# A change to a kernel

A Trainium2 kernel in raw Bass. Each change is traced through the code before it is run; then its result is given, and at the end why.

## The inputs

From the reference program:

~~~python
D_MODEL = 1024
BATCH = 1
SEQ = 512
DEPTH = 1
CHUNK = 64
Q_BLOCK = 128
N_MEM = 256
EPS = 1e-6
SB_HD = 128
SB_HEADS = D_MODEL // SB_HD
SB_W = SB_HEADS * SB_HD
ML_HEADS = 4
ML_HD = D_MODEL // ML_HEADS
ML_W = ML_HEADS * ML_HD
X_HEADS = 4
X_HD = D_MODEL // X_HEADS
X_W = X_HEADS * X_HD
CONV_W = 4
D_FF = 4 * D_MODEL
N_BRANCH = 3
IN_SIZES = (SB_W, SB_W, SB_W, ML_W, ML_W, ML_W, ML_W, ML_HEADS, ML_HEADS, X_W, N_BRANCH * D_MODEL)
IN_SPLITS = tuple(int(v) for v in np.cumsum(IN_SIZES)[:-1])
N_IN = int(sum(IN_SIZES))
GRID_W = 64
CTX_LEN = 256
N_BRANCH_2 = 4
MIX_WIDTH = D_MODEL // N_BRANCH_2
POOL_WINDOWS = (2, 4, 8, 16)
POOL_GROUPS = len(POOL_WINDOWS)
FNET_GROUPS = 4
HYENA_ORDER = 2
HYENA_BANDS = 16
HYENA_POS_DIM = 1 + 2 * HYENA_BANDS
HYENA_FILTER_HIDDEN = 64
HYENA_DECAY_TARGET = 1e-2
HYENA_FAST_DECAY = 0.3
HYENA_SLOW_DECAY = 1.5
HYENA_DECAY_SHIFT = 0.05
SHORT_CONV = 3
NA_HEAD_DIM = 64
NA_HEADS = MIX_WIDTH // NA_HEAD_DIM
NA_WIN_H = 8
def setup_inputs(seed=0):
    out = dict(first_inputs(seed))
    for name, value in second_inputs(seed + 1).items():
        if name != "x":
            out[name + "_2"] = value
    return out
def setup_inputs(seed=0):
    import zlib
    import numpy as np
    out = dict(_drawn_inputs(seed))
    spreads = {}
    factors = {'g_mix': 4.226,
     'b_gate': 8.0,
     'conv_b': 64.0,
     'ml_norm_g': 8.0,
     'g_mem': 8.0,
     'q_norm_g': 8.0,
     'k_norm_g': 8.0,
     'g_mlp': 3.335,
     'ctx_2': 6.533,
     'c_ctx_2': 3.08,
     'b_mod_2': 8.0,
     'norm1_g_2': 8.0,
     'norm2_g_2': 40.668,
     'pool_scale_2': 59.437,
     'hyena_conv_b_2': 29.659,
     'hyena_filt_w1_2': 6.187,
     'hyena_filt_b1_2': 8.0,
     'hyena_filt_w2_2': 5.972,
     'hyena_filt_b2_2': 8.0,
     'hyena_filt_w3_2': 5.218,
     'hyena_filt_b3_2': 39.774,
     'hyena_freq_2': 8.0,
     'na_rpb_2': 200.0,
     'ffn_conv_b_2': 200.0,
     'final_norm_g_2': 25.722}
    for name, (base, spread) in spreads.items():
        noise = np.random.default_rng([zlib.crc32(name.encode()), seed]).standard_normal(out[name].shape)
        drawn = base * np.exp(spread * noise) if base else spread * noise
        out[name] = jnp.asarray(drawn.astype(out[name].dtype))
    for name, factor in factors.items():
        out[name] = (out[name] * factor).astype(out[name].dtype)
    return out
~~~

## The kernel

This version passes the check below. Parts that the changes do not touch are left out, as marked.

~~~python
from contextlib import ExitStack
import numpy as np
import concourse.bass as bass
from concourse import mybir
F32 = mybir.dt.float32
F32R = mybir.dt.float32r
ALU = mybir.AluOpType
ACT = mybir.ActivationFunctionType
AX = mybir.AxisListType.X
P = 128
D = 1024
KT = D // P
S = 512
TT = S // P
M = 256
MT = M // P
EPS = 1e-6
SB_HEADS, SB_HD = 8, 128
ML_HEADS, ML_HD = 4, 256
X_HEADS, X_HD = 4, 256
FF_TILES = 4 * D // P
MIX = 256
GATES2 = 4
NA_HEADS, NA_HD = 4, 64
GRID = 64
# ... lines 26 to 30 left out
SLOTS = 4
# ... lines 32 to 37 left out
COL_AT, NCOLS = {}, 0
for _name, _n in COLS:
    COL_AT[_name] = NCOLS
# ... lines 41 to 72 left out
        self.prog, self.n, self.chunks = prog, n, chunks
        self.bodies, self.per, self.base, self.marks, self.heads = {}, {}, {}, {}, {}
class Engine:
    def __init__(self, prog, sem):
        self.prog, self.steps, self.counter = prog, [], Counter(sem)
    def do(self, emit, *waits, counter=None):
# ... lines 79 to 81 left out
        for w in waits:
# ... lines 83 to 86 left out
        if loop:
            waits = [w for w in waits if isinstance(w, Last) or w.loop is loop]
        def step(e, j):
            newest = {}
            for w in waits:
# ... lines 92 to 115 left out
        self.loop, self.marks, self.chunk = None, {}, 0
# ... lines 117 to 124 left out
    def mark(self, name, event):
        (self.loop.marks if self.loop else self.marks)[name] = event
        return event
    def last(self, name):
        if self.loop is None:
            return Last(self.marks.get(name))
        if name in self.loop.marks:
            return Last(self.loop.marks[name])
        return Last(self.marks.get(name), pending=self.loop, name=name)
# ... lines 134 to 137 left out
        first = self.chunk
        describe()
        assert self.chunk == first + chunks and chunks % SLOTS == 0
        self.chunk = first + chunks * n
# ... lines 142 to 145 left out
        for engine, body in loop.bodies.items():
# ... lines 147 to 161 left out
class Machine:
    def __init__(self, nc, total_chunks, stream):
        self.nc, self.prog, self.total, self.stream, self.loaded = nc, Program(), total_chunks, stream, 0
# ... lines 165 to 167 left out
        self.raw_in = [Counter(sem(f"raw_in{s}"), 16) for s in range(SLOTS)]
        self.hi_split, self.lo_split, self.used = (Counter(sem(n)) for n in ("hi_split", "lo_split", "chunk_used"))
        self.base = -(-nc.sbuf_base // 32) * 32 if isinstance(nc.sbuf_base, int) else 16896
        at = self.place
        self.raw = [at(f"raw{s}", 4 * s, [P, CHUNK]) for s in range(SLOTS)]
        self.whi = [at(f"whi{s}", 16 + 4 * s, [P, CHUNK], F32R) for s in range(SLOTS)]
        self.wlo = [at(f"wlo{s}", 32 + 4 * s, [P, CHUNK], F32R) for s in range(SLOTS)]
        self.bank = [nc.alloc_psum_tensor(f"bank{b}", [P, 512], F32) for b in range(8)]
    def place(self, name, kib, shape, dtype=F32):
        return self.nc.alloc_sbuf_tensor_at(name, shape, dtype, offset=self.base + int(kib * 1024))
# ... lines 178 to 182 left out
        raw = Event(self.raw_in[slot], 16 * (c // SLOTS + 1), loop, 16 * loop.chunks // SLOTS if loop else None)
        self.act.do(lambda e, j: e.activation(self.whi[slot][:], self.raw[slot][:], ACT.Copy),
                    raw, self.chunk_event(self.used, c - SLOTS), counter=self.hi_split)
    def take(self, matmuls, *waits):
        c, slot = self.prog.chunk, self.prog.chunk % SLOTS
        self.prog.chunk += 1
        if self.prog.loop or c + LEAD < self.total:
            self.split_high(c + LEAD)
        return self.pe.do(lambda e, j: matmuls(e, j, self.whi[slot], self.wlo[slot]),
                          self.chunk_event(self.lo_split, c), *waits, counter=self.used)
# ... lines 193 to 202 left out
    def load_chunks(self, upto):
        first, upto = self.loaded, min(upto, self.total)
        while self.loaded < min(SLOTS, upto) or (self.loaded < upto and self.loaded % SLOTS):
            c, s = self.loaded, self.loaded % SLOTS
            def one(e, _, c=c, s=s):
                if c >= SLOTS:
                    e.wait_ge(self.lo_split.sem, c - SLOTS + 1)
                e.dma_start(self.raw[s][:], self.stream[c]).then_inc(self.raw_in[s].sem, 16)
# ... lines 211 to 213 left out
        if rounds > 0:
            def many(e, _, first=self.loaded, rounds=rounds):
                with e.Fori(0, rounds) as j:
                    for s in range(SLOTS):
                        e.wait_ge(self.lo_split.sem, j * SLOTS + (first - SLOTS + s + 1))
                        e.dma_start(self.raw[s][:], self.stream[j * SLOTS + (first + s)]).then_inc(self.raw_in[s].sem, 16)
            self.sp.steps.append(many)
            self.loaded += rounds * SLOTS
        while self.loaded < upto:
            c, s = self.loaded, self.loaded % SLOTS
            def one(e, _, c=c, s=s):
                e.wait_ge(self.lo_split.sem, c - SLOTS + 1)
                e.dma_start(self.raw[s][:], self.stream[c]).then_inc(self.raw_in[s].sem, 16)
            self.sp.steps.append(one)
            self.loaded += 1
    def fetch(self, name, dst, src, *waits):
        self.load_chunks(self.prog.chunk + SLOTS)
        return self.sp.do(lambda e, j: e.dma_start(dst, src), *waits, counter=Counter(self.nc.alloc_semaphore(name), 16))
    def bank_free(self, b):
        return self.prog.last(f"bank{b} free")
    def free_bank(self, b, event):
        self.prog.mark(f"bank{b} free", event)
    def product_tile(self, b, hi, lo, *waits, kts=KT, cols=S, at=0, n=None):
        def mm(e, j, whi, wlo):
            out = self.bank[b][:, 0:cols]
            for k in range(kts):
                w = slice(k * P, (k + 1) * P)
                e.matmul(out, whi[:, w], hi[:, k, 0:cols], start=(k == 0), stop=False)
                e.matmul(out, whi[:, w], lo[:, k, 0:cols], start=False, stop=False)
                i = e.matmul(out, wlo[:, w], hi[:, k, 0:cols], start=False, stop=(k == kts - 1))
            return i
        return self.take(mm, self.bank_free(b), *waits)
    def product_rows(self, banks, hi, lo, k0, nk, width, total_k, *waits):
        def mm(e, j, whi, wlo):
            for t, b in enumerate(banks):
                tok = slice(t * P, (t + 1) * P)
                out = self.bank[b][:, 0:width]
                for n in range(nk):
                    k, w = k0 + n, slice(n * width, (n + 1) * width)
                    e.matmul(out, hi[:, k, tok], whi[:, w], start=(k == 0), stop=False)
                    e.matmul(out, lo[:, k, tok], whi[:, w], start=False, stop=False)
                    i = e.matmul(out, hi[:, k, tok], wlo[:, w], start=False, stop=(k == total_k - 1))
            return i
        if k0 == 0:
            waits = (*waits, *(self.bank_free(b) for b in banks))
        return self.take(mm, *waits)
    def split(self, hi, lo, src, *waits):
        a = self.act.do(lambda e, j: e.activation(hi(j), src(j), ACT.Copy), *waits)
        return self.dve.do(lambda e, j: e.tensor_tensor(lo(j), src(j), hi(j).bitcast(F32), ALU.subtract), a)
def program(nc, t):
# ... lines 264 to 266 left out
    prog, last, mark, place, bank = m.prog, m.prog.last, m.prog.mark, m.place, m.bank
    consts = place("consts", 48, [P, len(CONSTS), P])
    cols = place("cols", 53.5, [P, NCOLS])
    small = place("small", 55, [P, 256])
    C = {n: consts[:, i, :] for i, n in enumerate(CONSTS)}
    ident, ones = C["ident"], C["ones"]
    epsc = small[:, 255:256]
    def col(name, i=0):
# ... lines 275 to 282 stand in the diff
    got_x = m.fetch("in_x", x0[:], t["xT"])
    m.start_stream()
    eps_set = dve.do(lambda e, j: e.memset(epsc, EPS))
    def norm(src, n, hi, lo, gain, shift, sq, r, *ready):
# ... lines 287 to 297 left out
        for k in range(KT):
# ... lines 299 to 304 left out
            if shift is not None:
# ... lines 306 to 311 stand in the diff
        return Event(act.counter, act.counter.n)
    def pe_now():
        return Event(pe.counter, pe.counter.n)
    def used_now():
        return Event(m.used, m.used.n)
    sq = [place(f"sqa{i}", 120 + 2 * i, [P, S]) for i in range(2)]
    norm(x0, S, hhi, hlo, lambda k: col("g_mix", k), None, sq, place("ra", 124, [P, S]), got_x)
    h_ready = dve_now()
# ... lines 320 to 322 left out
    yhi, ylo = place("sb_yhi", 104, [P, KT, S], F32R), place("sb_ylo", 120, [P, KT, S], F32R)
# ... lines 324 to 327 left out
    def tiles_to(dst, scale, hi, lo, base=0, cols_=S, count=SLOTS):
        for u in range(count):
            b = prog.chunk % 4
            w = m.product_tile(b, hi, lo, h_ready, cols=cols_)
            ev = act.do(lambda e, j, u=u, b=b: e.activation(dst[:, j * SLOTS + (u + base), 0:cols_], bank[b][:, 0:cols_], ACT.Copy, scale=scale), w)
            m.free_bank(b, ev)
# ... lines 334 to 337 left out
        for tt in range(toks):
# ... lines 339 to 341 left out
    prog.loop_of(2, SLOTS, lambda: tiles_to(k_, 1.0, hhi, hlo))
    prog.loop_of(2, SLOTS, lambda: rows_to(hhi, hlo, 512, TT, lambda tt, ps, w: act.do(
# ... lines 344 to 349 stand in the diff
        return slice(CUT[c], CUT[c + 1])
    def diag(c):
        return slice(CUT[c], CUT[c] + P)
    def sb_head():
        ks = dve.do(lambda e, j: e.tensor_copy(kst[:], k_[:, j, :]), sb_in, last("sb kst read"))
        vs = dve.do(lambda e, j: e.tensor_copy(vst[:], v[:, :, bass.ds(j * P, P)]), sb_in, last("sb vst read"))
        for c in range(TT):
# ... lines 357 to 362 stand in the diff
        a = act.do(lambda e, j: e.activation(tmp[:], tmp[:], ACT.Ln, bias=1.0), a)
# ... lines 364 to 369 left out
        for c in range(TT):
# ... lines 371 to 377 left out
            r = pe.do(sums, s2)
# ... lines 379 to 392 stand in the diff
                b = prog.chunk % 4
                w = m.product_tile(b, hhi, hlo, h_ready)
                g = act.do(lambda e, j, b=b, half=half: e.activation(sig[half][:], bank[b][:], ACT.Sigmoid, bias=bias(j * 2 + half)),
                           w, last(f"sig{half} read"))
# ... lines 397 to 435 stand in the diff
            w = m.product_tile(b, hhi, hlo, h_ready)
# ... lines 437 to 444 left out
            a = act.do(lambda e, j, p=p: e.activation(csig[:], acc[p][:], ACT.Sigmoid), x, last("csig read"))
# ... lines 446 to 489 stand in the diff
    rden = small[:, 52:56]
    def ml_head():
# ... lines 492 to 495 left out
        for c in range(TT):
            def scores(e, j, c=c):
                for k in range(2):
                    i = e.matmul(bank[4 + c][:, 0:S - P * c], kst2[:, k, c * P:(c + 1) * P], mq[:, j * 2 + k, c * P:S],
                                 start=(k == 0), stop=(k == 1))
# ... lines 501 to 506 stand in the diff
            a = act.do(lambda e, j, c=c: e.activation(wgt[:, diag(c)], dg[:, c, :], ACT.Exp, bias=small[:, bass.ds(j + c * 4, 1)]),
                       d, ac, last("wgt read"))
            if c < TT - 1:
                a = act.do(lambda e, j, c=c: e.activation(wgt[:, CUT[c] + P:CUT[c + 1]], bank[3][:, (c + 1) * P:S], ACT.Exp,
                                                          bias=small[:, bass.ds(j + c * 4, 1)]))
# ... lines 512 to 517 left out
        for i in range(TT):
            def sums(e, j, i=i):
                for c in range(i + 1):
                    at = CUT[c] + (i - c) * P
# ... lines 522 to 538 stand in the diff
    def ml_out():
        for i in range(TT):
            x = dve.do(lambda e, j, i=i: e.tensor_scalar(hst[:, i, :], hm[:, j, i, :], small[:, bass.ds(j + (32 + i * 4), 1)], None, ALU.mult),
                       rms, last("hst turned"))
        for c in range(2):
# ... lines 544 to 549 left out
                                                                ALU.mult, ALU.mult), tr, v_read, last(f"row{c} read"))
            m.free_bank(4 + c, y)
# ... lines 552 to 558 stand in the diff
    xk = place("x_k", 128, [P, KT, M])
    xv = place("x_v", 136, [P, MT, D])
# ... lines 561 to 566 stand in the diff
    xpt = place("x_pt", 190, [P, MT, S])
    xr = place("x_r", 194, [P, S])
# ... lines 569 to 572 left out
    def mem_tiles(dst, hi, lo, ready, scale=None):
# ... lines 574 to 578 left out
    def mem_rows():
        for k0 in range(0, KT, 2):
            w = m.product_rows([0, 1], memhi, memlo, k0, 2, 512, KT, mem_ready)
# ... lines 582 to 600 stand in the diff
        for k in range(2):
# ... lines 602 to 617 stand in the diff
        qs = dve.do(lambda e, j: e.tensor_copy(xqst[:], xq[:, bass.ds(j * 2, 2), :]), rq_set, last("xqst read"))
        vs = dve.do(lambda e, j: e.tensor_copy(xvst[:], xv[:, :, bass.ds(j * X_HD, X_HD)]), last("xvst read"))
        for tt in range(TT):
# ... lines 621 to 623 left out
                return i
# ... lines 625 to 630 stand in the diff
            a = act.do(lambda e, j, tt=tt: e.activation(xp[:, tt, :], bank[4 + tt][:, 0:M], ACT.Exp, bias=nb[:, tt:tt + 1],
                                                        scale=small[:, bass.ds(j * 4 + (68 + tt), 1)], accum_out=rsum[:, tt:tt + 1]), x, last("xp read"))
# ... lines 633 to 635 left out
        for tt in range(TT):
            x2 = dve.do(lambda e, j, tt=tt: e.tensor_scalar(xp[:, tt, :], xp[:, tt, :], rinv[:, tt:tt + 1], None, ALU.mult), x)
        for mt in range(MT):
# ... lines 639 to 642 left out
            tr = pe.do(turn, x2, m.bank_free(4 + mt))
# ... lines 644 to 649 stand in the diff
                    i = e.matmul(bank[6 + c][:], xvst[:, mt, c * P:(c + 1) * P], xpt[:, mt, :], start=(mt == 0), stop=(mt == MT - 1))
                return i
            y = pe.do(out, a, vs, m.bank_free(6 + c))
# ... lines 653 to 660 stand in the diff
        def body():
            m.split(lambda j: hi[:, j, :], lambda j: lo[:, j, :], lambda j: src[:, j, :], *waits)
# ... lines 663 to 666 left out
    def add_tiles(hi, lo, ready, *waits):
        for u in range(SLOTS):
            b = prog.chunk % 4
            w = m.product_tile(b, hi, lo, ready)
            m.free_bank(b, dve.do(lambda e, j, u=u, b=b: e.tensor_tensor(resid[:, j * SLOTS + u, :], bank[b][:], resid[:, j * SLOTS + u, :], ALU.add),
                                  w, *waits))
# ... lines 673 to 676 left out
    h_ready = dve_now()
# ... lines 678 to 690 left out
    def down(hi, lo, nk, ready, finish):
        for n in range(nk // 2):
            def mm(e, j, whi, wlo, n=n):
                for o in range(4):
                    for kk in range(2):
                        k, w = 2 * n + kk, slice((kk * 4 + o) * P, (kk * 4 + o + 1) * P)
                        e.matmul(bank[o][:], whi[:, w], hi[:, k, :], start=(k == 0), stop=False)
                        e.matmul(bank[o][:], whi[:, w], lo[:, k, :], start=False, stop=False)
                        i = e.matmul(bank[o][:], wlo[:, w], hi[:, k, :], start=False, stop=(k == nk - 1))
                return i
# ... lines 701 to 703 left out
    for half in range(2):
        free = used_now()
        prog.loop_of(HALF // SLOTS, SLOTS, lambda: up_tiles(h_ready, free))
        u_ready = dve_now()
# ... lines 708 to 735 stand in the diff
    SH1, SC1, G1, SH2, SC2, G2 = range(0, 48, 8)
    for at, which, gain, scale in ((0, 0, "norm1_g", SC1), (8, 1, "norm1_g", SC1), (16, 0, "norm2_g", SC2)):
# ... lines 738 to 754 left out
    def sine(dst, ps, bias, *waits):
        f = cols[0:64, COL_AT["freq"]:COL_AT["freq"] + 1]
        x = dve.do(lambda e, j: e.tensor_scalar(fa[:], ps, bias, f, ALU.add, ALU.mult), *waits)
# ... lines 758 to 769 left out
    for tt in range(TT):
        for half in range(2):
# ... lines 772 to 779 left out
        for half in range(2):
# ... lines 781 to 795 left out
    for tt in range(TT):
# ... lines 797 to 805 left out
            def mm(e, j, whi, wlo, n=n):
                for f in range(2):
                    for k in range(TT):
                        w = slice((f * TT + k) * P, (f * TT + k + 1) * P)
                        e.matmul(bank[2 * n + f][:], whi[:, w], hi[:, k, :], start=(k == 0), stop=False)
                        e.matmul(bank[2 * n + f][:], whi[:, w], lo[:, k, :], start=False, stop=False)
                        i = e.matmul(bank[2 * n + f][:], wlo[:, w], hi[:, k, :], start=False, stop=(k == TT - 1))
                return i
# ... lines 814 to 832 left out
        m.free_bank(b, act.do(lambda e, j, i=i, b=b: e.activation(kctx[:, i, :], bank[b][:, 0:M], ACT.Copy), w))
    for k0 in (0, 4):
        w = m.product_rows([0, 1], chi, clo, k0, 4, MIX, KT, ctx_ready)
    for tt in range(MT):
        m.free_bank(tt, act.do(lambda e, j, tt=tt: e.activation(vctx[:, tt, :], bank[tt][:, 0:MIX], ACT.Copy), w))
# ... lines 838 to 840 left out
    h_ready = dve_now()
# ... lines 842 to 848 left out
        m.free_bank(b, act.do(lambda e, j, i=i, b=b: e.activation(pj[:, i, :], bank[b][:], ACT.Copy), w))
    for k0 in (0, 4):
        w = m.product_rows([0, 1, 2, 3], hhi, hlo, k0, 4, MIX, KT, h_ready)
    for tt in range(TT):
        m.free_bank(tt, act.do(lambda e, j, tt=tt: e.activation(nv[:, tt, :], bank[tt][:, 0:MIX], ACT.Copy), w))
# ... lines 854 to 893 left out
    for tt in range(TT):
# ... lines 895 to 899 left out
    def positions(sets, ready):
        for s, parts in enumerate(sets):
            for n in range(2):
                def mm(e, j, whi, wlo, s=s, n=n, parts=parts):
                    for i in range(2):
                        for kk in range(2):
                            w = slice(kk * 512, (kk + 1) * 512)
                            vhi, vlo = parts(2 * n + kk, i)
                            e.matmul(bank[i][:], vhi, whi[:, w], start=(s == 0 and n == 0 and kk == 0), stop=False)
                            e.matmul(bank[i][:], vlo, whi[:, w], start=False, stop=False)
                            ins = e.matmul(bank[i][:], vhi, wlo[:, w], start=False, stop=(s == 1 and n == 1 and kk == 1))
                    return ins
# ... lines 912 to 920 left out
        m.free_bank(i, m.split(lambda j, i=i: yhi2[:, 2 + i, :], lambda j, i=i: ylo2[:, 2 + i, :], lambda j, i=i: bank[i][:], w))
    fnet_done = used_now()
    hpad = place("hy_pad", 203, [P, S + 2])
    zh, zl = place("hy_zh", 154, [P, TT, MIX], F32R), place("hy_zl", 158, [P, TT, MIX], F32R)
# ... lines 925 to 931 stand in the diff
        a = act.do(lambda e, j, i=i: e.activation(hpad[:, 1:S + 1], pj[:, HY + i, :], ACT.Copy), x)
# ... lines 933 to 936 left out
    for order in range(2):
# ... lines 938 to 946 left out
        for s, dst in enumerate((zc, zs)):
            for n in range(2):
                def mm(e, j, whi, wlo, n=n):
                    for f in range(2):
                        for k in range(TT):
                            w = slice((f * TT + k) * P, (f * TT + k + 1) * P)
                            out = bank[2 * n + f][:, 0:MIX]
                            e.matmul(out, whi[:, w], zh[:, k, :], start=(k == 0), stop=False)
                            e.matmul(out, whi[:, w], zl[:, k, :], start=False, stop=False)
                            ins = e.matmul(out, wlo[:, w], zh[:, k, :], start=False, stop=(k == TT - 1))
                    return ins
# ... lines 958 to 980 left out
    NE = 2 * ROWS - 2
    bias = place("na_bias", 138, [P, NA_HEADS, NE * GRID])
# ... lines 983 to 1032 left out
    y_ready = dve_now()
# ... lines 1034 to 1043 left out
            def mm(e, j, whi, wlo):
                for b in range(GATES2):
                    for k in range(2):
                        wt = slice((2 * b + k) * P, (2 * b + k + 1) * P)
                        e.matmul(bank[4 + b][:], whi[:, wt], yhi2[:, 2 * b + k, :], start=(k == 0), stop=False)
                        e.matmul(bank[4 + b][:], whi[:, wt], ylo2[:, 2 * b + k, :], start=False, stop=False)
                        ins = e.matmul(bank[4 + b][:], wlo[:, wt], yhi2[:, 2 * b + k, :], start=False, stop=(k == 1))
                return ins
# ... lines 1052 to 1063 left out
    def gated_add(gate, store_at=None):
# ... lines 1065 to 1075 left out
    h_ready = dve_now()
# ... lines 1077 to 1106 left out
    for half in range(2):
        down(fhi, flo, FFN_TILES, f_ready, lambda o, w, half=half: gated_add(G2)(o, lambda j: half * 4 + o, w))
# ... lines 1109 to 1125 left out
def stream_plan():
    plan = []
    full = list(range(KT))
    def tiles(w, first, n, ks=full):
        for i in range(n):
            plan.append((w, ks, first + i * P, P))
    def rows(w, first, width, n, k_tiles=KT):
# ... lines 1133 to 1136 left out
    def gated(gate_first, proj):
        for i in range(KT):
            tiles("w_in", gate_first + i * P, 1)
            tiles(proj, i * P, 1)
    sbq, sbk, sbv, mq, mk, mv, mo = (i * D for i in range(7))
    mi = 7 * D
    xq = mi + 2 * ML_HEADS
    gate = xq + D
# ... lines 1145 to 1162 stand in the diff
        for g in range(2):
# ... lines 1164 to 1170 stand in the diff
    k_at = MIX * 6
# ... lines 1172 to 1198 left out
    before = (r[:, None] < r[None, :])
# ... lines 1200 to 1252 left out
    w_i, w_f = np.zeros((D, P), f), np.zeros((D, P), f)
# ... lines 1254 to 1261 left out
    for dst, (name, ks, first, width) in zip(stream, plan):
# ... lines 1263 to 1272 left out
        at = 64 * (g % 2)
# ... lines 1274 to 1290 left out
~~~

## The check

Each version is built for the chip and then run in the instruction-level simulator with its race detector on. The run must end, and the outputs must be finite and agree with the reference within bounds. A version can fail by a data race, a semaphore race, a deadlock, NaN or inf, wrong values, a read of memory that it has not written, or a refusal by the build. The simulator fills memory that was never written with NaN and refuses most reads of bytes that still belong to an earlier tile.

## Change 1, to the kernel above

~~~diff
--- before.py
+++ after.py
@@ -275,8 +275,10 @@
         return cols[:, COL_AT[name] + i:COL_AT[name] + i + 1]
     hhi, hlo = place("hhi", 56, [P, KT, S], F32R), place("hlo", 72, [P, KT, S], F32R)
     resid = place("resid", 88, [P, KT, S])
-    sig = [place(f"sig{i}", 200 + 2 * i, [P, S]) for i in range(2)]
-    prod = place("prod", 204, [P, S])
+    sig = [place(f"sig{i}", 184.5 + 2 * i, [P, S]) for i in range(2)]
+    prod = place("prod", 188.5, [P, S])
+    crhs = place("crhs", 206.5, [P, KT, 4], F32R)
+    mod = place("mod", 206.625, [P, 48, 2])
     got_consts = m.fetch("in_consts", consts[:], t["consts"])
     got_cols = m.fetch("in_cols", cols[:], t["cols"])
     x0 = place("x0", 104, [P, KT, S])
@@ -306,6 +308,24 @@
                 v = dve.do(lambda e, j, k=k, q=q: e.tensor_scalar(q[:, 0:n], q[:, 0:n], shift(k), None, ALU.add), v)
             mark(f"sq{k % 2} read", m.split(lambda j, k=k: hi[:, k, 0:n], lambda j, k=k: lo[:, k, 0:n],
                                             lambda j, q=q: q[:, 0:n], v))
+    cin = cols[:, COL_AT["c"]:COL_AT["c"] + 16].rearrange("p (w k) -> p k w", w=2)
+    cact, csg = (small[:, i:i + 16].rearrange("p (k w) -> p k w", w=2) for i in (184, 200))
+    a = act.do(lambda e, j: e.activation(csg, cin, ACT.Sigmoid), got_cols)
+    x = dve.do(lambda e, j: e.tensor_tensor(cact, csg, cin, ALU.mult), a)
+    a = act.do(lambda e, j: e.activation(crhs[:, :, 0:2], cact, ACT.Copy), x)
+    c_ready = dve.do(lambda e, j: e.tensor_tensor(crhs[:, :, 2:4], cact, crhs[:, :, 0:2].bitcast(F32), ALU.subtract), a)
+    def mod_chunk(b, at):
+        def mm(e, j, whi, wlo):
+            for k in range(KT):
+                w = slice(k * P, (k + 1) * P)
+                e.matmul(bank[b][:, 0:4], whi[:, w], crhs[:, k, :], start=(k == 0), stop=False, skip_group_check=True)
+                i = e.matmul(bank[b][:, 0:2], wlo[:, w], crhs[:, k, 0:2], start=False, stop=(k == KT - 1), skip_group_check=True)
+            return i
+        w = m.take(mm, m.bank_free(b), c_ready)
+        m.free_bank(b, dve.do(lambda e, j: e.tensor_reduce(mod[:, at(j), :], bank[b][:, 0:4].rearrange("p (s w) -> p w s", s=2), AX, ALU.add), w))
+    def raw_tile(b, dst, *waits):
+        w = m.product_tile(b, hhi, hlo, h_ready)
+        m.free_bank(b, act.do(lambda e, j: e.activation(dst(j), bank[b][:], ACT.Copy), w, *waits))
     def dve_now():
         return Event(dve.counter, dve.counter.n)
     def act_now():
@@ -344,6 +364,7 @@
         lambda e, j: e.activation(v[:, tt, bass.ds(j * 512, 512)], ps, ACT.Copy), w)))
     sb_in = act_now()
     CUT = [0, 512, 896, 1152, 1280]
+    mo = place("ml_o", 190.5, [P, KT, S])
     kst = place("sb_kst", 172, [P, S])
     vst = place("sb_vst", 174, [P, TT, P])
     def span(c):
@@ -357,6 +378,8 @@
             z = pe.do(lambda e, j, c=c: e.matmul(bank[4 + c][:, 0:S - P * c], kst[:, c * P:(c + 1) * P], q[:, j, c * P:S],
                                                  start=True, stop=False, skip_group_check=True), ks, m.bank_free(4 + c))
         mark("sb kst read", z)
+        raw_tile(0, lambda j: resid[:, j, :])
+        mod_chunk(2, lambda j: j * 2)
         for c in range(TT):
             a = act.do(lambda e, j, c=c: e.activation(tmp[:, span(c)], bank[4 + c][:, 0:S - P * c], ACT.Abs), z, last("sb tmp read"))
         a = act.do(lambda e, j: e.activation(tmp[:], tmp[:], ACT.Exp, scale=-1.0), a)
@@ -379,14 +402,33 @@
             x = act.do(lambda e, j, c=c: e.activation(att[:, span(c)], bank[4 + c][:, 0:S - P * c], ACT.Exp), r, last("sb att read"))
             m.free_bank(4 + c, x)
         mark("sb spl read", r)
+        raw_tile(1, lambda j: mo[:, j, :])
+        mod_chunk(2, lambda j: j * 2 + 1)
         for c in range(TT):
             y = pe.do(lambda e, j, c=c: e.matmul(bank[3][:, c * P:S], vst[:, c, :], att[:, span(c)], start=(c == 0), stop=(c == TT - 1),
                                                  skip_group_check=True), x, vs, m.bank_free(3))
         mark("sb vst read", y)
         mark("sb att read", y)
         m.free_bank(3, m.split(lambda j: yhi[:, j, :], lambda j: ylo[:, j, :], lambda j: bank[3][:], y))
-    prog.loop_of(SB_HEADS, 0, sb_head)
-    def gated_projection(branch, bhi, blo, bias, kts=KT, scale_of=None):
+    prog.loop_of(SB_HEADS, SLOTS, sb_head)
+    def stored_gates(first, raw, bhi, blo, bias):
+        y_ready, raw_in = dve_now(), act_now()
+        def body():
+            for u in range(SLOTS):
+                b, half = prog.chunk % 4, u % 2
+                g = act.do(lambda e, j, u=u, half=half: e.activation(sig[half][:], raw[:, j * SLOTS + u, :], ACT.Sigmoid, bias=bias(j * SLOTS + u)),
+                           raw_in, y_ready, last(f"sig{half} read"))
+                w = m.product_tile(b, bhi, blo, y_ready)
+                if first:
+                    x = dve.do(lambda e, j, b=b, u=u, half=half: e.tensor_tensor(resid[:, j * SLOTS + u, :], bank[b][:], sig[half][:], ALU.mult), w, g)
+                    m.free_bank(b, x)
+                else:
+                    x = dve.do(lambda e, j, b=b, half=half: e.tensor_tensor(prod[:], bank[b][:], sig[half][:], ALU.mult), w, g, last("prod read"))
+                    m.free_bank(b, x)
+                    mark("prod read", dve.do(lambda e, j, u=u: e.tensor_tensor(resid[:, j * SLOTS + u, :], resid[:, j * SLOTS + u, :], prod[:], ALU.add), x))
+                mark(f"sig{half} read", x)
+        prog.loop_of(2, SLOTS, body)
+    def gated_projection(bhi, blo, bias):
         y_ready = dve_now()
         def body():
             for half in range(2):
@@ -397,39 +439,61 @@
                 m.free_bank(b, g)
                 b = prog.chunk % 4
                 w = m.product_tile(b, bhi, blo, y_ready)
-                if branch == 0:
-                    x = dve.do(lambda e, j, b=b, half=half: e.tensor_tensor(resid[:, j * 2 + half, :], bank[b][:], sig[half][:], ALU.mult), w, g)
-                    m.free_bank(b, x)
-                else:
-                    x = dve.do(lambda e, j, b=b, half=half: e.tensor_tensor(prod[:], bank[b][:], sig[half][:], ALU.mult), w, g, last("prod read"))
-                    m.free_bank(b, x)
-                    mark("prod read", dve.do(lambda e, j, half=half: e.tensor_tensor(resid[:, j * 2 + half, :], resid[:, j * 2 + half, :], prod[:], ALU.add), x))
+                x = dve.do(lambda e, j, b=b, half=half: e.tensor_tensor(prod[:], bank[b][:], sig[half][:], ALU.mult), w, g, last("prod read"))
+                m.free_bank(b, x)
+                mark("prod read", dve.do(lambda e, j, half=half: e.tensor_tensor(resid[:, j * 2 + half, :], resid[:, j * 2 + half, :], prod[:], ALU.add), x))
                 mark(f"sig{half} read", x)
         prog.loop_of(KT // 2, SLOTS, body)
     def colj(name, i):
         return cols[:, bass.ds(i + COL_AT[name], 1)]
-    gated_projection(0, yhi, ylo, lambda i: colj("b_gate", i))
+    stored_gates(True, resid, yhi, ylo, lambda i: colj("b_gate", i))
     sb_done = used_now()
     mq = place("ml_q", 104, [P, KT, S])
     mk = place("ml_k", 120, [P, KT, S])
     hm = place("ml_hm", 120, [P, ML_HEADS, TT, ML_HD])
     mv = place("ml_v", 136, [P, TT, ML_HEADS, ML_HD + 1])
-    mo = place("ml_o", 152.25, [P, KT, S])
-    wgt = place("ml_w", 168.5, [P, 1280])
-    pmat = place("ml_p", 173.5, [P, 1280])
-    kst2 = place("ml_kst", 178.5, [P, 2, S])
-    rows = [place(f"ml_row{i}", 182.5 + 2 * i, [P, S]) for i in range(4)]
-    pad = [place(f"ml_pad{i}", 182.5 + 2.25 * i, [P, S + 3]) for i in range(2)]
-    acc = [place(f"ml_acc{i}", 187 + 2 * i, [P, S]) for i in range(2)]
-    csig = place("ml_csig", 191, [P, S])
-    selst = place("ml_sel", 193, [P, P])
-    dg = place("ml_dg", 193.5, [P, TT, P])
-    hst = place("ml_hst", 195.5, [P, TT, ML_HD])
-    sqs = place("ml_sqs", 199.5, [P, 128])
+    wgt = place("ml_w", 152.25, [P, 1280])
+    pmat = place("ml_p", 157.25, [P, 1280])
+    kst2 = place("ml_kst", 162.25, [P, 2, S])
+    rows = [place(f"ml_row{i}", 166.25 + 2 * i, [P, S]) for i in range(4)]
+    pad = [place(f"ml_pad{i}", 152.25 + 2.25 * i, [P, S + 3]) for i in range(2)]
+    acc = [place(f"ml_acc{i}", 156.75 + 2 * i, [P, S]) for i in range(2)]
+    csig = place("ml_csig", 160.75, [P, S])
+    selst = place("ml_sel", 176.75, [P, P])
+    dg = place("ml_dg", 177.25, [P, TT, P])
+    hst = place("ml_hst", 179.25, [P, TT, ML_HD])
     mhi, mlo = place("ml_yhi", 104, [P, KT, S], F32R), place("ml_ylo", 136, [P, KT, S], F32R)
     for i in range(2):
         zero = dve.do(lambda e, j, i=i: e.memset(pad[i][:, 0:3], 0.0), sb_done)
     onescol = dve.do(lambda e, j: e.memset(mv[:, :, :, ML_HD:ML_HD + 1], 1.0), sb_done)
+    bi = prog.chunk % 4
+    wi = m.product_tile(bi, hhi, hlo, h_ready)
+    bf = prog.chunk % 4
+    wf = m.product_tile(bf, hhi, hlo, h_ready)
+    r_i, r_f, r_t, r_a = rows
+    f1 = act.do(lambda e, j: e.activation(r_f[:], bank[bf][:], ACT.Identity, bias=col("b_f")), wf, sb_done)
+    i1 = act.do(lambda e, j: e.activation(r_i[:], bank[bi][:], ACT.Identity, bias=col("b_i")), wi, sb_done)
+    m.free_bank(bi, i1)
+    m.free_bank(bf, f1)
+    a = act.do(lambda e, j: e.activation(r_t[:], r_f[:], ACT.Abs), f1, i1)
+    a = act.do(lambda e, j: e.activation(r_t[:], r_t[:], ACT.Exp, scale=-1.0), a)
+    a = act.do(lambda e, j: e.activation(r_t[:], r_t[:], ACT.Ln, bias=1.0), a)
+    x = dve.do(lambda e, j: e.scalar_tensor_tensor(r_f[:], r_f[:], 0.0, r_t[:], ALU.min, ALU.subtract), a)
+    x1 = dve.do(lambda e, j: e.memset(r_a[:], 1.0), sb_done)
+    x = dve.do(lambda e, j: e.tensor_tensor_scan(r_t[:], r_a[:], r_f[:], 0.0, ALU.mult, ALU.add), x, x1)
+    x = dve.do(lambda e, j: e.tensor_tensor(r_i[:], r_i[:], r_t[:], ALU.subtract), x)
+    x = dve.do(lambda e, j: e.tensor_tensor_scan(r_f[:], r_a[:], r_i[:], 0.0, ALU.mult, ALU.max), x)
+    x = dve.do(lambda e, j: e.tensor_tensor(r_t[:], r_t[:], r_f[:], ALU.add), x)
+    acol = small[:, 0:16].rearrange("p (t h) -> p t h", t=TT)
+    gcol = small[:, 16:32].rearrange("p (t h) -> p t h", t=TT)
+    for tt in range(TT):
+        ta = pe.do(lambda e, j, tt=tt: e.transpose(bank[4][:, tt * P:(tt + 1) * P], r_i[:, tt * P:(tt + 1) * P], ident), x, m.bank_free(4))
+        tg = pe.do(lambda e, j, tt=tt: e.transpose(bank[5][:, tt * P:(tt + 1) * P], r_t[:, tt * P:(tt + 1) * P], ident), x, m.bank_free(5))
+    ac = act.do(lambda e, j: e.activation(acol, bank[4][:].rearrange("p (t c) -> p t c", t=TT)[:, :, 0:ML_HEADS], ACT.Copy), tg)
+    m.free_bank(4, ac)
+    gc = act.do(lambda e, j: e.activation(gcol, bank[5][:].rearrange("p (t c) -> p t c", t=TT)[:, :, 0:ML_HEADS], ACT.Exp, scale=-1.0), tg)
+    m.free_bank(5, gc)
+    rows_in = act_now()
     def conv_tiles(dst, first):
         for u in range(SLOTS):
             b, p = prog.chunk % 4, u % 2
@@ -446,44 +510,15 @@
             x = dve.do(lambda e, j, u=u, p=p: e.tensor_tensor(dst[:, j * SLOTS + u, :], acc[p][:], csig[:], ALU.mult), a, sb_done)
             mark(f"acc{p} read", x)
             mark("csig read", x)
-    prog.loop_of(2, SLOTS, lambda: conv_tiles(mq, 0))
+    def with_out_gates():
+        conv_tiles(mq, 0)
+        for u in range(SLOTS):
+            act.do(lambda e, j, u=u: e.activation(mo[:, j * SLOTS + u, :], mo[:, j * SLOTS + u, :], ACT.Sigmoid), act_now())
+    prog.loop_of(2, SLOTS, with_out_gates)
     prog.loop_of(2, SLOTS, lambda: conv_tiles(mk, 8))
     conv_done = dve_now()
     prog.loop_of(2, SLOTS, lambda: rows_to(hhi, hlo, 512, TT, lambda tt, ps, w: act.do(
         lambda e, j: e.activation(mv[:, tt, bass.ds(j * 2, 2), 0:ML_HD], ps.rearrange("p (h d) -> p h d", h=2), ACT.Copy), w, sb_done)))
-    def out_gate_tiles():
-        for u in range(SLOTS):
-            b = prog.chunk % 4
-            w = m.product_tile(b, hhi, hlo, h_ready)
-            m.free_bank(b, act.do(lambda e, j, u=u, b=b: e.activation(mo[:, j * SLOTS + u, :], bank[b][:], ACT.Sigmoid), w, sb_done))
-    prog.loop_of(2, SLOTS, out_gate_tiles)
-    bi = prog.chunk % 4
-    wi = m.product_tile(bi, hhi, hlo, h_ready)
-    bf = prog.chunk % 4
-    wf = m.product_tile(bf, hhi, hlo, h_ready)
-    r_i, r_f, r_t, r_a = rows
-    f1 = act.do(lambda e, j: e.activation(r_f[:], bank[bf][:], ACT.Identity, bias=col("b_f")), wf, conv_done)
-    i1 = act.do(lambda e, j: e.activation(r_i[:], bank[bi][:], ACT.Identity, bias=col("b_i")), wi, conv_done)
-    m.free_bank(bi, i1)
-    m.free_bank(bf, f1)
-    a = act.do(lambda e, j: e.activation(r_t[:], r_f[:], ACT.Abs), f1, i1)
-    a = act.do(lambda e, j: e.activation(r_t[:], r_t[:], ACT.Exp, scale=-1.0), a)
-    a = act.do(lambda e, j: e.activation(r_t[:], r_t[:], ACT.Ln, bias=1.0), a)
-    x = dve.do(lambda e, j: e.scalar_tensor_tensor(r_f[:], r_f[:], 0.0, r_t[:], ALU.min, ALU.subtract), a)
-    x1 = dve.do(lambda e, j: e.memset(r_a[:], 1.0), conv_done)
-    x = dve.do(lambda e, j: e.tensor_tensor_scan(r_t[:], r_a[:], r_f[:], 0.0, ALU.mult, ALU.add), x, x1)
-    x = dve.do(lambda e, j: e.tensor_tensor(r_i[:], r_i[:], r_t[:], ALU.subtract), x)
-    x = dve.do(lambda e, j: e.tensor_tensor_scan(r_f[:], r_a[:], r_i[:], 0.0, ALU.mult, ALU.max), x)
-    x = dve.do(lambda e, j: e.tensor_tensor(r_t[:], r_t[:], r_f[:], ALU.add), x)
-    acol = small[:, 0:16].rearrange("p (t h) -> p t h", t=TT)
-    gcol = small[:, 16:32].rearrange("p (t h) -> p t h", t=TT)
-    for tt in range(TT):
-        ta = pe.do(lambda e, j, tt=tt: e.transpose(bank[4][:, tt * P:(tt + 1) * P], r_i[:, tt * P:(tt + 1) * P], ident), x, m.bank_free(4))
-        tg = pe.do(lambda e, j, tt=tt: e.transpose(bank[5][:, tt * P:(tt + 1) * P], r_t[:, tt * P:(tt + 1) * P], ident), x, m.bank_free(5))
-    ac = act.do(lambda e, j: e.activation(acol, bank[4][:].rearrange("p (t c) -> p t c", t=TT)[:, :, 0:ML_HEADS], ACT.Copy), tg)
-    m.free_bank(4, ac)
-    gc = act.do(lambda e, j: e.activation(gcol, bank[5][:].rearrange("p (t c) -> p t c", t=TT)[:, :, 0:ML_HEADS], ACT.Exp, scale=-1.0), tg)
-    m.free_bank(5, gc)
     ml_in = act_now()
     ssq = small[:, 32:48]
     den = small[:, 48:52]
@@ -501,6 +536,8 @@
                 return i
             sc = pe.do(scores, ks, m.bank_free(4 + c))
         mark("ml kst read", sc)
+        for u in range(2):
+            mod_chunk(u, lambda j, u=u: j * 4 + (16 + u))
         for c in range(TT):
             d = dve.do(lambda e, j, c=c: e.tensor_tensor(dg[:, c, :], bank[3][:, c * P:(c + 1) * P], C["hide_after"], ALU.add), mx, last("dg read"))
         for c in range(TT):
@@ -522,17 +559,20 @@
                     ins = e.matmul(bank[4 + i][:, 0:ML_HD + 1], pmat[:, at:at + P], mv[:, c, j, :], start=(c == 0), stop=(c == i))
                 return ins
             n = pe.do(sums, x, onescol)
+            if i == 1:
+                mod_chunk(2, lambda j: j * 4 + 18)
             d = act.do(lambda e, j, i=i: e.activation(den[:, i:i + 1], bank[4 + i][:, ML_HD:ML_HD + 1], ACT.Abs), n, last("den read"))
             d = dve.do(lambda e, j, i=i: e.tensor_scalar(den[:, i:i + 1], den[:, i:i + 1], small[:, bass.ds(j + (16 + i * 4), 1)], None, ALU.max), d, gc)
             d = dve.do(lambda e, j, i=i: e.reciprocal(rden[:, i:i + 1], den[:, i:i + 1]), d, last("rden read"))
             a = act.do(lambda e, j, i=i: e.activation(hm[:, j, i, :], bank[4 + i][:, 0:ML_HD], ACT.Copy, scale=rden[:, i:i + 1]), d, ks)
             m.free_bank(4 + i, a)
             a2 = act.do(lambda e, j, i=i: e.activation(hst[:, i, :], hm[:, j, i, :], ACT.Square, accum_out=small[:, bass.ds(j + (32 + i * 4), 1)]), a, last("hst read"))
+        mod_chunk(0, lambda j: j * 4 + 19)
         mark("rden read", a)
         mark("den read", d)
         mark("hst read", a2)
         mark("pmat read", n)
-    prog.loop_of(ML_HEADS, 0, ml_head)
+    prog.loop_of(ML_HEADS, SLOTS, ml_head)
     a = act.do(lambda e, j: e.activation(ssq, ssq, ACT.Sqrt, bias=epsc, scale=1.0 / ML_HD), act_now())
     rms = dve.do(lambda e, j: e.reciprocal(ssq, ssq), a)
     v_read = pe_now()
@@ -552,7 +592,7 @@
             mark(f"row{c} read", m.split(lambda j, c=c: mhi[:, j * 2 + c, :], lambda j, c=c: mlo[:, j * 2 + c, :], lambda j, c=c: rows[c][:], y))
         mark("hst turned", tr)
     prog.loop_of(ML_HEADS, 0, ml_out)
-    gated_projection(1, mhi, mlo, lambda i: colj("b_gate", i + 8))
+    gated_projection(mhi, mlo, lambda i: colj("b_gate", i + 8))
     ml_done = used_now()
     mem = place("x_mem", 104, [P, KT, M])
     memhi, memlo = place("x_memhi", 112, [P, KT, M], F32R), place("x_memlo", 120, [P, KT, M], F32R)
@@ -561,6 +601,7 @@
     xq = place("x_q", 144, [P, KT, S])
     xhi, xlo = place("x_yhi", 144, [P, KT, S], F32R), place("x_ylo", 160, [P, KT, S], F32R)
     xsq = place("x_sq", 176, [P, 2, S])
+    xsqk = place("x_sqk", 200, [P, 2, M])
     xqst = place("x_qst", 180, [P, 2, S])
     xvst = place("x_vst", 184, [P, MT, X_HD])
     xp = place("x_p", 186, [P, TT, M])
@@ -582,19 +623,27 @@
         for tt in range(MT):
             m.free_bank(tt, act.do(lambda e, j, tt=tt: e.activation(xv[:, tt, bass.ds(j * 512, 512)], bank[tt][:], ACT.Copy), w, ml_done))
     prog.loop_of(2, SLOTS, mem_rows)
-    prog.loop_of(2, SLOTS, lambda: tiles_to(xq, 1.0, hhi, hlo))
-    xq_done = act_now()
+    xk_done = act_now()
+    mem_done = used_now()
+    xgate = place("x_gate", 104, [P, KT, S])
     gqk = small[:, 64:66]
     x = dve.do(lambda e, j: e.tensor_tensor(gqk, cols[:, COL_AT["q_norm_g"]:COL_AT["q_norm_g"] + 2],
                                             cols[:, COL_AT["k_norm_g"]:COL_AT["k_norm_g"] + 2], ALU.mult))
     gqk_set = dve.do(lambda e, j: e.tensor_scalar(gqk, gqk, X_HD ** -0.5, None, ALU.mult), x)
     def x_norms():
-        a = act.do(lambda e, j: e.activation(xsq[:, :, 0:M], xk[:, bass.ds(j * 2, 2), :], ACT.Square), xq_done, last("xsq read"))
+        for k in range(2):
+            raw_tile(k, lambda j, k=k: xq[:, j * 2 + k, :], ml_done)
+            squared = act.do(lambda e, j, k=k: e.activation(xsq[:, k, :], bank[k][:], ACT.Square), last("xsq read"))
+            m.free_bank(k, squared)
+        for k in range(2):
+            raw_tile(2 + k, lambda j, k=k: xgate[:, j * 2 + k, :], mem_done)
+        a = act.do(lambda e, j: e.activation(xsqk[:], xk[:, bass.ds(j * 2, 2), :], ACT.Square), xk_done, last("xsqk read"))
         def over_head(e, j):
             for k in range(2):
-                i = e.matmul(bank[4][:, 0:M], ones, xsq[:, k, 0:M], start=(k == 0), stop=(k == 1))
+                i = e.matmul(bank[4][:, 0:M], ones, xsqk[:, k, :], start=(k == 0), stop=(k == 1))
             return i
         s_ = pe.do(over_head, a, m.bank_free(4))
+        mark("xsqk read", s_)
         a = act.do(lambda e, j: e.activation(xr[:, 0:M], bank[4][:, 0:M], ACT.Sqrt, bias=epsc, scale=1.0 / X_HD), s_, last("xr read"))
         m.free_bank(4, a)
         x = dve.do(lambda e, j: e.reciprocal(xr[:, 0:M], xr[:, 0:M]), a)
@@ -602,16 +651,15 @@
             x = dve.do(lambda e, j, k=k: e.scalar_tensor_tensor(xk[:, j * 2 + k, :], xk[:, j * 2 + k, :], gqk[:, k:k + 1], xr[:, 0:M],
                                                                 ALU.mult, ALU.mult), x, gqk_set)
         mark("xr read", x)
-        a = act.do(lambda e, j: e.activation(xsq[:], xq[:, bass.ds(j * 2, 2), :], ACT.Square), s_)
         def columns(e, j):
             for tt in range(TT):
                 for k in range(2):
                     i = e.matmul(bank[5][:, tt:tt + 1], xsq[:, k, tt * P:(tt + 1) * P], ones[:, 0:1], start=(k == 0), stop=(k == 1))
             return i
-        c = pe.do(columns, a, m.bank_free(5))
+        c = pe.do(columns, squared, m.bank_free(5))
         mark("xsq read", c)
         m.free_bank(5, act.do(lambda e, j: e.activation(small[:, bass.ds(j * 4 + 68, 4)], bank[5][:, 0:TT], ACT.Sqrt, bias=epsc, scale=1.0 / X_HD), c))
-    prog.loop_of(X_HEADS, 0, x_norms)
+    prog.loop_of(X_HEADS, SLOTS, x_norms)
     rq_set = dve.do(lambda e, j: e.reciprocal(small[:, 68:84], small[:, 68:84]), act_now())
     mxs, nb, rsum, rinv = small[:, 84:88], small[:, 88:92], small[:, 92:96], small[:, 96:100]
     def x_head():
@@ -625,6 +673,8 @@
             lg = pe.do(logits, qs, m.bank_free(4 + tt))
             x = dve.do(lambda e, j, tt=tt: e.tensor_reduce(mxs[:, tt:tt + 1], bank[4 + tt][:, 0:M], AX, ALU.max), lg, last("mxs read"))
         mark("xqst read", lg)
+        for u in range(2):
+            mod_chunk(u, lambda j, u=u: j * 4 + (32 + u))
         x = dve.do(lambda e, j: e.scalar_tensor_tensor(nb, mxs, -1.0, small[:, bass.ds(j * 4 + 68, 4)], ALU.mult, ALU.mult), x, last("nb read"))
         mark("mxs read", x)
         for tt in range(TT):
@@ -644,6 +694,8 @@
             a = act.do(lambda e, j, mt=mt: e.activation(xpt[:, mt, :], bank[4 + mt][:], ACT.Copy), tr, last("xpt read"))
             m.free_bank(4 + mt, a)
         mark("xp read", tr)
+        for u in range(2, 4):
+            mod_chunk(u % 3, lambda j, u=u: j * 4 + (32 + u))
         for c in range(2):
             def out(e, j, c=c):
                 for mt in range(MT):
@@ -653,8 +705,8 @@
             m.free_bank(6 + c, m.split(lambda j, c=c: xhi[:, j * 2 + c, :], lambda j, c=c: xlo[:, j * 2 + c, :], lambda j, c=c: bank[6 + c][:], y))
         mark("xpt read", y)
         mark("xvst read", y)
-    prog.loop_of(X_HEADS, 0, x_head)
-    gated_projection(2, xhi, xlo, lambda i: colj("b_gate", i + 16))
+    prog.loop_of(X_HEADS, SLOTS, x_head)
+    stored_gates(False, xgate, xhi, xlo, lambda i: colj("b_gate", i + 16))
     x_done = used_now()
     mixhi, mixlo = place("mixhi", 104, [P, KT, S], F32R), place("mixlo", 120, [P, KT, S], F32R)
     def split_all(hi, lo, src, n, *waits):
@@ -708,28 +760,7 @@
         prog.loop_of(2, HALF // 2, lambda: down(uhi, ulo, HALF, u_ready, lambda o, w: dve.do(
             lambda e, j: e.tensor_tensor(resid[:, j * 4 + o, :], bank[o][:], resid[:, j * 4 + o, :], ALU.add), w)))
     ff_done = used_now()
-    cact = place("cact", 104, [P, KT, 2])
-    csg = place("csg", 104.25, [P, KT, 2])
-    crhs = place("crhs", 104.5, [P, KT, 4], F32R)
-    mod = place("mod", 202.5, [P, 48, 2])
     gsc = small[:, 100:148]
-    cin = cols[:, COL_AT["c"]:COL_AT["c"] + 16].rearrange("p (w k) -> p k w", w=2)
-    a = act.do(lambda e, j: e.activation(csg[:], cin, ACT.Sigmoid), ff_done)
-    x = dve.do(lambda e, j: e.tensor_tensor(cact[:], csg[:], cin, ALU.mult), a)
-    a = act.do(lambda e, j: e.activation(crhs[:, :, 0:2], cact[:], ACT.Copy), x)
-    c_ready = dve.do(lambda e, j: e.tensor_tensor(crhs[:, :, 2:4], cact[:], crhs[:, :, 0:2].bitcast(F32), ALU.subtract), a)
-    def mod_tiles():
-        for u in range(SLOTS):
-            b = prog.chunk % 4
-            def mm(e, j, whi, wlo, b=b):
-                for k in range(KT):
-                    w = slice(k * P, (k + 1) * P)
-                    e.matmul(bank[b][:, 0:4], whi[:, w], crhs[:, k, :], start=(k == 0), stop=False, skip_group_check=True)
-                    i = e.matmul(bank[b][:, 0:2], wlo[:, w], crhs[:, k, 0:2], start=False, stop=(k == KT - 1), skip_group_check=True)
-                return i
-            w = m.take(mm, m.bank_free(b), c_ready)
-            m.free_bank(b, dve.do(lambda e, j, u=u, b=b: e.tensor_reduce(mod[:, j * SLOTS + u, :], bank[b][:, 0:4].rearrange("p (s w) -> p w s", s=2), AX, ALU.add), w))
-    prog.loop_of(48 // SLOTS, SLOTS, mod_tiles)
     x = dve_now()
     for w in range(2):
         x = dve.do(lambda e, j, w=w: e.tensor_tensor(mod[:, :, w], mod[:, :, w], cols[:, COL_AT["b_mod"]:COL_AT["b_mod"] + 48], ALU.add), x)
@@ -925,7 +956,7 @@
     zc, zs = place("hy_zc", 104, [P, TT, MIX]), place("hy_zs", 108, [P, TT, MIX])
     t1, t2 = place("hy_t1", 176, [P, TT, MIX]), place("hy_t2", 192, [P, TT, MIX])
     ych, ycl = place("hy_ych", 154, [P, TT, MIX], F32R), place("hy_ycl", 158, [P, TT, MIX], F32R)
-    ysh, ysl = place("hy_ysh", 203, [P, TT, MIX], F32R), place("hy_ysl", 172, [P, TT, MIX], F32R)
+    ysh, ysl = place("hy_ysh", 202.5, [P, TT, MIX], F32R), place("hy_ysl", 172, [P, TT, MIX], F32R)
     x = dve.do(lambda e, j: e.memset(hpad[:, 0:1], 0.0), pj_done)
     x = dve.do(lambda e, j: e.memset(hpad[:, S + 1:S + 2], 0.0), pj_done)
     for i in range(6):
@@ -1145,18 +1176,26 @@
     tiles("w_in", sbq, 8)
     tiles("w_in", sbk, 8)
     rows("w_in", sbv, 512, 2)
-    gated(gate, "w_sb_proj")
+    for h in range(SB_HEADS):
+        tiles("w_in", gate + h * P, 1)
+        tiles("w_mod", 2 * h * P, 1)
+        tiles("w_in", mo + h * P, 1)
+        tiles("w_mod", (2 * h + 1) * P, 1)
+    tiles("w_sb_proj", 0, 8)
+    tiles("w_i", 0, 1)
+    tiles("w_f", 0, 1)
     tiles("w_in", mq, 8)
     tiles("w_in", mk, 8)
     rows("w_in", mv, 512, 2)
-    tiles("w_in", mo, 8)
-    tiles("w_i", 0, 1)
-    tiles("w_f", 0, 1)
+    tiles("w_mod", 16 * P, 16)
     gated(gate + D, "w_ml_proj")
     tiles("w_mem_kv", 0, 8)
     rows("w_mem_kv", D, 512, 2)
-    tiles("w_in", xq, 8)
-    gated(gate + 2 * D, "w_x_proj")
+    for h in range(X_HEADS):
+        tiles("w_in", xq + h * X_HD, 2)
+        tiles("w_in", gate + 2 * D + h * X_HD, 2)
+    tiles("w_mod", 32 * P, 16)
+    tiles("w_x_proj", 0, 8)
     tiles("w_out", 0, 8)
     for half in range(2):
         tiles("w_ff1", half * 2 * D, 16)
@@ -1164,7 +1203,6 @@
             for n in range(FF_TILES // 4):
                 k = half * (FF_TILES // 2) + 2 * n
                 plan.append(("w_ff2", [k, k + 1], g * 512, 512))
-    tiles("w_mod", 0, 48)
     for mat in ("cos0", "sin0"):
         for n in range(2):
             plan.append((mat, "pairs", 2 * n, P))
~~~

### Trace

1. The diff, in order.
   - sig moves to 184.5–188.5, prod to 188.5–190.5. New crhs takes 206.5–206.625 and mod 206.625–207.
   - The conditioning product (cact, csg in `small` 184–215), `mod_chunk` and `raw_tile` are set up early.
   - mo moves to 190.5–206.5. `sb_head` takes four chunks: bank 0 (gate into resid), bank 2 (mod), bank 1 (mo), bank 2 (mod).
   - `stored_gates` is new; `gated_projection` keeps only the adding form.
   - The ml buffers move to 152.25–183.25, and sqs goes.
   - The w_i/w_f block moves ahead of the convolutions. mo's sigmoid becomes in-place ACT work inside the first convolution loop.
   - `ml_head`, `x_norms` and `x_head` take four chunks each; xgate (104–120) and xsqk (200–202) are new.
   - The late mod loop goes, ysh moves to 202.5, and the stream plan is reordered.

2. Space at the top, in bytes from the base. crhs is 8·4·4 = 128 bytes, from 211456 to 211584. mod is 48·2·4 = 384 bytes, ending at 211968, which is 207 KiB. The old ysh ended at 203 + 4 = 207 KiB as well, so the top does not grow. The new ysh ends at 206.5, just below crhs.

3. Does the stream match the takes? In `sb_head`, trip j takes gate j, mod 2j, mo j, mod 2j+1, and the plan lists `gate + h * P`, `2 * h * P`, `mo + h * P`, `(2 * h + 1) * P`. For ml, trip 0 takes 16, 17, 18, 19 and trip 3 takes 28 to 31. x trip 3 takes 44 to 47. `x_norms` takes two query tiles and then two gate tiles, as planned. Each body takes four chunks, so `chunks % SLOTS == 0` holds. Chunks ahead of the convolutions: 24 + 32 + 8 + 2 = 66, so later slots start at 2; a slot is `c % SLOTS` and repeats every four chunks, so that closes.

4. PSUM. sb uses bank 3 and banks 4–7 in the printed lines, and the new takes use 0, 1 and 2. In `mod_chunk` the first matmul starts columns 0:4, and later ones add to 0:4 and 0:2. The Trainium skill says a starting matmul clears the written bits of its whole bank over the quadrants written; no other open group shares banks 0–2, so no sum is lost. DVE reads four columns and writes SBUF, which is legal. In `x_norms`, `squared` reads bank k behind a copy on ACT that waited for the product, and `m.free_bank(k, squared)` covers both reads.

5. Who writes crhs and mod before their reads? ACT forms csg after got_cols, DVE cact, ACT the high half, DVE the low half; `c_ready` reaches the PE through `mod_chunk`. The 48 rows of mod are all written before b_mod is added. The waits chain correctly.

6. `stored_gates(True, ...)`: can DVE overwrite resid before ACT has read the raw gate? The multiply waits for `w, g`, and g is that read. sig's first write waits for y_ready, the last DVE split of sb, which follows the last PE product. The second use reads xgate behind raw_in. xgate overlays mem and memhi, and its copy waits for mem_done. These close. The placements of tmp, spl, att, q, k_ and v are left out, so their overlap with resid and mo cannot be tested here.

7. The moved rows (166.25–174.25) share no bytes with pad, acc and csig (152.25–162.75), so computing rows before the convolutions is safe. Their first writes wait for sb_done. csig overlays kst2 at 162.25–162.75; csig's reader is DVE's multiply, and `ml_in` follows all convolution ACT work. acol and gcol precede ml_in too.

8. The in-place output gate: `act.do(lambda ...: e.activation(mo..., mo..., ACT.Sigmoid), act_now())`, called inside `with_out_gates`, which is a loop body. What event is that? `act_now` returns `Event(act.counter, act.counter.n)` with no loop argument. Loop events carry one, as in `Event(self.raw_in[slot], 16 * (c // SLOTS + 1), loop, ...)`. So this event belongs to no loop.

9. What does `do` make of it? Inside a loop, `waits = [w for w in waits if isinstance(w, Last) or w.loop is loop]` drops it from the body. Waits from outside a loop, such as h_ready and sb_done, must therefore be taken elsewhere; the loop record has `heads`, the place for waits taken once before the body. The lines that fill heads are left out.

10. Which value would the head wait carry? Let N be ACT's count when the loop opens. `with_out_gates` describes `conv_tiles(mq, 0)` first: four takes, each putting a `split_high` on ACT (counted on hi_split), plus at least the printed sigmoid into csig per tile on ACT's own counter. A loop event's value is its first-trip value plus a per-trip stride, as raw_in shows, and the loop keeps a `base` and a `per`, so the counter advances while the body is described. On that reading, at u = 0 `act_now()` is at least N + 4, at u = 1 at least N + 5, at u = 3 at least N + 7.

11. Run by hand: ACT finishes the pre-loop work and its counter stands at N. At the loop head it waits for its own counter to reach N + 4 or more. Only ACT's first-trip instructions raise it, and they stand behind that wait. ACT stops. The PE then lacks split chunks, DVE lacks csig, and SP waits for lo_split. Trip 0 never begins, so the middle and last trips are not reached.

12. Could the wait be meant as a pre-loop one? `rows_in = act_now()`, taken just before these loops, holds N and would cover the raw mo copies, but no printed line uses it. If the counter did not move during description, or own-counter head waits were dropped, the loop would run. The passing chains wait on ACT's own events (`Abs`, then `Exp`, with `a`), which gives no sign of such a drop.

13. Forecast: placements, chunk order, banks and data waits close where printed. The risk met first is the in-loop `act_now()`, which puts ACT in wait for its own later increments on every schedule. Two things stay open: the unprinted lines on heads and the unprinted sb placements. A hang is the likelier end.

Verdict before the run: it deadlocks (chance of passing: 36 in 100).

### Result

The version passed the check.

## Why change 1 passed

A near version read memory that it had not written, or went out of bounds:

~~~text
RuntimeError: Attempt to read data for sbuf tensor mod_71 (id: 28) accessed memory that's potentially conflicting with
  - hy_ysh_190 (line 177, 
~~~

From that version to this one (the hunks that bear on the fault; 4 others are left out):

~~~diff
--- before.py
+++ after.py
@@ -955,5 +957,5 @@
     t1, t2 = place("hy_t1", 176, [P, TT, MIX]), place("hy_t2", 192, [P, TT, MIX])
     ych, ycl = place("hy_ych", 154, [P, TT, MIX], F32R), place("hy_ycl", 158, [P, TT, MIX], F32R)
-    ysh, ysl = place("hy_ysh", 203, [P, TT, MIX], F32R), place("hy_ysl", 172, [P, TT, MIX], F32R)
+    ysh, ysl = place("hy_ysh", 202.5, [P, TT, MIX], F32R), place("hy_ysl", 172, [P, TT, MIX], F32R)
     x = dve.do(lambda e, j: e.memset(hpad[:, 0:1], 0.0), pj_done)
     x = dve.do(lambda e, j: e.memset(hpad[:, S + 1:S + 2], 0.0), pj_done)
~~~

The riskiest place is the top of SBUF. `mod` now sits at 206.625 and holds 48·2·4 = 384 bytes, so it ends at 207 KiB; `crhs` occupies 206.5 to 206.625. `hy_ysh` is 4·256·4 = 4096 bytes. At 203 it would span 203 to 207 and cover both. `place("hy_ysh", 202.5, ...)` ends it at exactly 206.5, where `crhs` begins.

`crhs` is dead once the last `mod_chunk` has run. `mod` is not: the message shows a read of it that meets `hy_ysh`. Most of the code around that read is left out, but `gated_add(G2)` still follows the Hyena part.

The near version kept 203, and its run stopped on a read of `mod_71` "potentially conflicting with" `hy_ysh_190`. Of the differing lines shown, only the `hy_ysh` placement changes that overlap. The new `xsqk`, 200 to 202, is clear of it.

Before change 1, `hy_ysh` at 203 was safe because `mod` stood at 202.5 and ended at 202.875. Moving `mod` removed that protection.

The rule is the check's stated one: most reads of bytes that still belong to an earlier tile are refused. The addresses come from the code.

On a chip. No chip run of this version is shown, and a pass in the simulator leaves that open.

The trace in hindsight. Steps 10 and 11 went wrong, and step 13 builds its forecast on them. Step 8 reads `act_now()` inside `with_out_gates` correctly as an `Event` with no loop argument. Step 10 then assumes that it carries N + 4 or more, and step 11 that ACT waits for this at the loop head. No printed line shows either; step 9 itself says that the code filling `heads` is left out. The printed line, `w.loop is loop`, shows only the wait being dropped from the body, so no hang followed from it.

The needed order exists without that wait. The last `mo` copy frees bank 1, the first product of `stored_gates` in bank 1 waits for that, the last one's multiply frees the bank in turn for `wf` (chunk 65, 65 % 4 = 1), and `f1` on ACT waits for `wf` before the convolution loops.

Step 2 had the deciding sums, including `hy_ysh` ending at 206.5 under `crhs`. It framed them as the top not growing and did not say that the old offset would now cover `mod`, which is still needed later.

To carry over. When a buffer moves to an earlier first write at a new address, add up in bytes every later buffer placed over that address and check which of the two is read afterwards. A wait whose handling is not printed does not establish a hang.
